# A change to a kernel

A Trainium2 kernel in raw Bass. Each change is traced through the code before it is run; then its result is given, and at the end why.

## The inputs

From the reference program:

~~~python
D_MODEL = 1024
BATCH = 1
SEQ = 512
DEPTH = 1
DEC_BATCH = 8
DEC_SEQ = 4
PAST_LEN = 2048
PAGE_SIZE = 128
SSD_HEADS = 8
SSD_HEAD_DIM = 64
SSD_INNER = SSD_HEADS * SSD_HEAD_DIM
SSD_GROUPS = 2
SSD_STATE = 128
SSD_CONV = 4
SSD_CHUNK = 128
CONV_DIM = SSD_INNER + 2 * SSD_GROUPS * SSD_STATE
ATT_HEADS = 8
ATT_HEAD_DIM = 64
ATT_INNER = ATT_HEADS * ATT_HEAD_DIM
IDX_HEADS = 8
IDX_DIM = 64
TOPK_MAX = 256
Q_BLOCK = 128
N_BUCKETS = 32
MAX_DISTANCE = 128
MEM_TOKENS = 256
MEM_HEADS = 4
MEM_HEAD_DIM = 128
MEM_INNER = MEM_HEADS * MEM_HEAD_DIM
PEER_HEADS = 8
PEER_KEYS = 128
PEER_EXPERTS = PEER_KEYS * PEER_KEYS
PEER_HALF = 128
PEER_QDIM = 2 * PEER_HALF
PEER_TOPK = 16
PEER_BLOCK = 128
MIX_WIDTH = SSD_INNER + ATT_INNER
IN_SPLITS = (SSD_INNER, CONV_DIM, SSD_HEADS, ATT_INNER, ATT_INNER, ATT_INNER, IDX_HEADS * IDX_DIM, IDX_DIM, IDX_HEADS)
IN_COLS = sum(IN_SPLITS)
ALPHA = (2.0 * DEPTH) ** 0.25
BETA = (8.0 * DEPTH) ** -0.25
LN_EPS = 1e-5
~~~

The reference program's inputs, by name, type and shape:

~~~text
x_prompt: float32 [1, 512, 1024]
mem_prompt: float32 [1, 256, 1024]
x_sample: float32 [8, 4, 1024]
cache_k: float32 [161, 128, 8, 64]
cache_v: float32 [161, 128, 8, 64]
cache_kidx: float32 [161, 128, 64]
cache_mem_k: float32 [8, 256, 4, 128]
cache_mem_v: float32 [8, 256, 4, 128]
state_ssm: float32 [8, 8, 64, 128]
state_conv: float32 [8, 3, 1024]
page_table: int32 [8, 16]
w_in: float32 [1024, 3664]
conv_w: float32 [4, 1024]
conv_b: float32 [1024]
dt_bias: float32 [8]
a_log: float32 [8]
d_skip: float32 [8]
ssd_norm_w: float32 [512]
rel_bias: float32 [32, 8]
w_out: float32 [1024, 1024]
ln1_g: float32 [1024]
ln1_b: float32 [1024]
w_cq: float32 [1024, 512]
w_ck: float32 [1024, 512]
w_cv: float32 [1024, 512]
w_co: float32 [512, 1024]
ln2_g: float32 [1024]
ln2_b: float32 [1024]
peer_wq: float32 [1024, 2048]
peer_subkeys: float32 [8, 2, 128, 128]
peer_u: float32 [16384, 1024]
peer_v: float32 [16384, 1024]
ln3_g: float32 [1024]
ln3_b: float32 [1024]
~~~

## The kernel

This version passes the check below. Parts that the changes do not touch are left out, as marked.

~~~python
import itertools
from contextlib import ExitStack
import numpy as np
import concourse.bass as bass
from concourse import mybir
F32 = mybir.dt.float32
F32R = mybir.dt.float32r
I32 = mybir.dt.int32
U32 = mybir.dt.uint32
ALU = mybir.AluOpType
ACT = mybir.ActivationFunctionType
AX_X = mybir.AxisListType.X
P = 128
D = 1024
KD = D // P
SEQ, NB, TS = 512, 8, 4
NS = NB * TS
NT = SEQ + NS
HALF = NT // 2
NTILE = SEQ // P + 1
STILE = NTILE - 1
H, HD = 8, 64
CONV = 1024
NPAGE, PAGE = 16, 128
PAST = NPAGE * PAGE
# ... lines 26 to 28 left out
MH, MD, MEM = 4, 128, 256
PH, NKEYS, TOPK = 8, 128, 16
ALPHA = 2.0 ** 0.25
EPS = 1e-5
NOT_SELECTED = -1e30
NOT_CAUSAL = -2e38
# ... lines 35 to 42 stand in the diff
SAME_AT = sum(n for _, n in ATT_CONST[:[n for n, _ in ATT_CONST].index("same_token")])
VEC = {}
_at = 0
# ... lines 46 to 49 left out
CONSTS = 13
def rows(t):
    return P if t < STILE else NS
def cols(t):
    return slice(t * P, t * P + rows(t))
# ... lines 55 to 60 left out
    def __call__(self, ins, sem=None):
        sem = self.own if sem is None else sem
        self.count_up(ins, sem)
        self.eng.wait_ge(sem, self.count[id(sem)])
class Ctx:
    def __init__(self, nc, A):
        self.nc, self.A = nc, A
        self.stack, self.sems = ExitStack(), []
        self.psum = self.stack.enter_context(nc.psum_tensor("psum", [P, 8, 512], F32))
        self.bank = [self.psum[:, i] for i in range(8)]
    def pair(self, i):
        return self.psum[:, 2 * i:2 * i + 2, 0:HALF]
    def keep(self, stack, name, shape, side="left"):
        return stack.enter_context(self.nc.sbuf_tensor(name, shape, F32, side=side))
    def sem(self, name, software_dma=False):
        s = self.nc.alloc_semaphore(name)
        if not software_dma:
            self.sems.append(s)
        return s
# ... lines 80 to 94 left out
KIDX_SP = 3
def mask_of(c, t):
    return c.mixedT[:, 4:5 + t, cols(t)]
# ... lines 98 to 106 left out
def load_kidx(c, eng, first, end, arrived):
    for n in range(first, min(end, NB * NPAGE)):
        b, j = n // NPAGE, n % NPAGE
        half = slice(HD * (b % 2), HD * (b % 2) + HD)
        page = eng.value_load(c.ptab[0:1, n:n + 1], min_val=0, max_val=c.A["kidxT"].shape[0] - 1)
        eng.dma_start(c.kidx[half, b // 2, j * PAGE:(j + 1) * PAGE],
                      c.A["kidxT"][bass.ds(page, 1)].rearrange("a d n -> d (a n)")).then_inc(arrived, 16)
def stage_front(c):
    nc, A, bank = c.nc, c.A, c.bank
    RING = 3
    NROWS = (NB + 1) * (TS + 3)
    with ExitStack() as es:
# ... lines 119 to 121 left out
        z = sb("z", [P, NTILE, 512])
        xT = sb("xT", [P, KD, NT])
        wblk = sb("wblk", [P, RING, KD, P])
        wrow = c.kidx[:].rearrange("p (i r) n -> p i (r n)", i=2).rearrange("p i (k n) -> p i k n", k=KD)
        wsmall = sb("wsmall", [P, KD, NSMALL])
# ... lines 127 to 136 left out
        dtN, aN = sb("dtN", [P, NTILE, H]), sb("aN", [P, NTILE, H])
        negA = sb("negA", [P, H])
        u, w1, w2 = sb("sp_u", [P, NTILE, H]), sb("sp_1", [P, NTILE, H]), sb("sp_2", [P, NTILE, H])
# ... lines 140 to 149 left out
        aexp64 = segM[:].rearrange("p a h n -> p (a h n)")[0:NS, 0:H * HD].rearrange("p (h d) -> p h d", h=H)
# ... lines 151 to 161 left out
        names = ("const", "conv_in", "wsmall_in", "state_conv_in", "mem_in", "stT_in", "stN_in", "bias_in", "filled",
                 "emptied", "pad", "crow_st", "mem_st", "bias_st")
        f = {n: c.sem("front_" + n, n in ("const", "crow_st", "mem_st")) for n in names}
        x_in = [c.sem(f"x_in{k}") for k in range(KD)]
# ... lines 166 to 172 left out
                 "m_ready", "y_mm", "y_done", "rms_pre", "rms_sqrt", "yn_ready", "ynT_mm", "ynT_ev",
                 "xdd_ready", "st_mm", "h_ready", "ho_mm", "ho_ev", "ns_mm", "ns_ev", "eD_mm", "eD_done", "ctm",
                 "store")
# ... lines 176 to 189 stand in the diff
        slots += [("q", j, q) for j in range(1, 4) for q in range(2)]
        at = {name: g for g, name in enumerate(slots)}
        last_of = {b: max(g for n, g in at.items() if n[:2] == b) for b in blocks}
        def slot(name):
            return bank[6 + at[name] % 2]
        def by_head(ap, n, width=HD):
            return ap.unsqueeze(2).to_broadcast([n, H, width])
        with nc.Block() as block:
            @block.sync
            def _(sp):
                def weights(i):
                    kind, j = blocks[i]
                    if i >= RING:
                        sp.wait_ge(f["filled"], last_of[blocks[i - RING]] + 1)
# ... lines 204 to 210 stand in the diff
                    sp.dma_start(xT[:, k], A["xT"][:, k]).then_inc(x_in[k], 16)
                for i in range(RING):
                    weights(i)
# ... lines 214 to 225 left out
                sp.wait_ge(f["filled"], at[("crow", 1)] + 1)
# ... lines 227 to 229 left out
                sp.wait_ge(f["emptied"], at[("bias",)] + 1)
# ... lines 231 to 234 left out
                sp.wait_ge(f["filled"], at[("z", 4)] + 1)
# ... lines 236 to 241 left out
                sp.dma_start(A["ssm_p"].rearrange("(k p) n -> p k n", p=P), ssmo[:]).then_inc(s["store"], 16)
                sp.wait_ge(s["ns_ev"], NB)
                sp.dma_start(A["ssm_s"].rearrange("b (k p) n -> p b k n", p=P), stN).then_inc(s["store"], 16)
# ... lines 245 to 251 stand in the diff
            @block.tensor
            def _(pe):
                def take(name):
                    if at[name] >= 2:
                        pe.wait_ge(f["emptied"], at[name] - 1)
                    return slot(name)
                def project(kind, j):
                    i = blocks.index((kind, j))
                    pe.wait_ge(blk_in[i % RING], 16 * (i // RING + 1))
                    for q in range(2):
                        dst = take((kind, j, q))
                        for k in range(KD):
# ... lines 264 to 278 stand in the diff
                    if t == 0:
                        pe.wait_ge(row_in[i], 16)
                    for k in range(KD):
                        ins = nc.tensor.matmul(dst[0:rows(t)], xT[:, k, cols(t)], wrow[:, i, k],
                                               start=k == 0, stop=k == KD - 1)
                    ins.then_inc(f["filled"], 1)
                def bias_rows():
                    dst = take(("bias",))
                    pe.wait_ge(f["bias_in"], 32)
                    nc.tensor.matmul(dst[0:H, 0:3 * P], relb[:], onehot[:], start=True, stop=True
                                     ).then_inc(f["filled"], 1)
                def conv_rows(i):
                    dst = take(("crow", i))
                    pe.wait_ge(f["emptied"], at[("x", 7, 1)] + 1)
                    for j in range(4):
                        ins = nc.tensor.transpose(dst[0:NROWS, j * P:(j + 1) * P],
                                                  convin_s[:, 4 * i + j].rearrange("p b t -> p (b t)"), c.ident[:])
                    ins.then_inc(f["filled"], 1)
                def memory(j):
                    i = blocks.index(("mem", j))
                    pe.wait_ge(blk_in[i % RING], 16 * (i // RING + 1))
                    dst = take(("mem", j))
# ... lines 301 to 305 left out
                    ins.then_inc(f["filled"], 1)
                def memory_rows(j):
                    dst = take(("memrow", j))
                    pe.wait_ge(f["emptied"], at[("mem", j)] + 1)
                    src = c.mkT[:, j] if j < MH else mvT[:, j % 2]
                    for m in range(2):
                        ins = nc.tensor.transpose(dst[:, m * P:(m + 1) * P], src[:, m * P:(m + 1) * P], c.ident[:])
                    ins.then_inc(f["filled"], 1)
                def key_rows(j):
                    dst = take(("krow", j))
                    pe.wait_ge(f["emptied"], at[("k", min(j, 3), 1)] + 1)
                    if j < 4:
                        for t in range(STILE):
                            ins = nc.tensor.transpose(dst[:, t * P:(t + 1) * P], c.kT[:, j, cols(t)], c.ident[:])
                    else:
                        for i in range(4):
                            ins = nc.tensor.transpose(dst[0:NS, i * P:(i + 1) * P], c.kT[:, i, SEQ:NT], c.ident[:])
                    ins.then_inc(f["filled"], 1)
                def turn(t):
                    if t:
                        pe.wait_ge(s["h_ready"], t)
                    for k in range(6):
                        dst = bank[0][0:rows(t), k * P:(k + 1) * P] if k < 4 else \
                            bank[1][0:rows(t), (k - 4) * P:(k - 3) * P]
                        ins = nc.tensor.transpose(dst, xbcT[k][:, cols(t)], c.ident[:])
                    ins.then_inc(s["tr_mm"], 1)
                def sums(t):
# ... lines 333 to 340 left out
                    for g in range(2):
                        ins = nc.tensor.matmul(bank[5][0:n, 256 + g * n:256 + (g + 1) * n], xbcT[4 + g][:, cols(t)],
                                               xbcT[6 + g][:, cols(t)], start=True, stop=True)
                    ins.then_inc(s["cum_mm"], 1)
                def outputs(t):
# ... lines 346 to 349 left out
                    for h in range(H):
                        ins = nc.tensor.matmul(bank[4][0:n, h * HD:(h + 1) * HD], M[0:n, h, 0:n],
                                               xd[0:n, h * HD:(h + 1) * HD], start=True, stop=True)
# ... lines 353 to 360 left out
                    elif t:
                        for g in range(2):
                            ins = nc.tensor.matmul(bank[0][0:n, g * 256:(g + 1) * 256], xbcT[6 + g][:, cols(t)],
# ... lines 364 to 371 left out
                def turn_back(t):
                    n = rows(t)
                    pe.wait_ge(s["yn_ready"], t + 1)
                    for k in range(4):
                        ins = nc.tensor.transpose(bank[4][:, k * n:(k + 1) * n], y[0:n, k * P:(k + 1) * P],
                                                  c.ident[0:n, 0:n])
                    ins.then_inc(s["ynT_mm"], 1)
                def new_states():
                    pe.wait_ge(s["h_ready"], STILE)
                    for k in range(4):
                        ins = nc.tensor.transpose(bank[3][:, k * P:(k + 1) * P], hT[:, k * P:(k + 1) * P], c.ident[:])
                    ins.then_inc(s["ho_mm"], 1)
                    pe.wait_ge(s["xdd_ready"], NTILE)
# ... lines 385 to 396 left out
                def token_scores(t):
                    nk = (t + 1) * P
                    for h in range(H):
                        n, half = t * H + h, slice(HD * (h % 2), HD * (h % 2) + HD)
                        if n >= 2:
# ... lines 402 to 412 stand in the diff
                turn(0)
                sums(0)
                wide_rows("z", 0)
# ... lines 416 to 444 left out
                    new_state(b)
                wide_rows("v", 4)
                for b in range(5, NB):
# ... lines 448 to 456 stand in the diff
                project("k", 1)
                key_rows(0)
                token_scores(2)
                project("k", 2)
                key_rows(1)
                project("k", 3)
                key_rows(2)
                project("q", 0)
# ... lines 465 to 467 left out
                for j in range(1, 4):
                    project("q", j)
            @block.scalar
            def _(act):
                link = Link(act, a_own)
                def empty(name, pairs):
                    act.wait_ge(f["filled"], at[name] + 1)
                    for n, (dst, src) in enumerate(pairs):
                        ins = nc.scalar.activation(dst, src, ACT.Copy)
                    ins.then_inc(f["emptied"], 1)
                def conv_input(j):
                    src = slot(("x", j, 0))
                    empty(("x", j, 0), [(convin_p[:, j, 3:3 + HALF], src[:, 0:HALF])])
                    src, n = slot(("x", j, 1)), SEQ - HALF
                    empty(("x", j, 1), [(convin_s[:, j, 0:NB, 3:3 + TS],
                                         src[:, n:HALF].rearrange("p (b t) -> p b t", b=NB)),
                                        (convin_s[:, j, NB, TS:TS + 3], src[:, n - 3:n]),
                                        (convin_p[:, j, 3 + HALF:3 + SEQ], src[:, 0:n])])
# ... lines 486 to 491 left out
                def gate(t):
# ... lines 493 to 495 left out
                    act.wait_ge(f["filled"], at[("z", t)] + 1)
                    nc.scalar.activation(z[0:n, t], slot(("z", t))[0:n], ACT.Silu).then_inc(f["emptied"], 1)
                def value(t):
                    empty(("v", t), [(c.v[0:rows(t), t], slot(("v", t))[0:rows(t)])])
                def halves(kind, j, dst):
                    for q in range(2):
                        empty((kind, j, q), [(dst[:, q * HALF:(q + 1) * HALF], slot((kind, j, q))[:, 0:HALF])])
                def memory(j):
                    if j >= MH + 2:
                        act.wait_ge(f["filled"], at[("memrow", j - 2)] + 1)
                    if j == MH:
                        act.wait_ge(conv_done, 2 * KD)
                    empty(("mem", j), [(c.mkT[:, j] if j < MH else mvT[:, j % 2], slot(("mem", j))[:, 0:MEM])])
                def memory_rows(j):
                    dst = (mko if j < MH else c.mv)[:, :, (j % MH) * P:(j % MH + 1) * P]
                    empty(("memrow", j), [(dst, slot(("memrow", j))[:, 0:MEM].rearrange("p (m n) -> p m n", m=2))])
                def conv_rows(i):
                    empty(("crow", i), [(crow[:, i * 512:(i + 1) * 512], slot(("crow", i))[0:NROWS])])
                def key_rows(j):
# ... lines 515 to 517 left out
                    empty(("krow", j), [(krow[0:n, j % 3], slot(("krow", j))[0:n])])
# ... lines 519 to 529 left out
                def turn_back(t):
                    n = rows(t)
                    act.wait_ge(s["ynT_mm"], t + 1)
                    nc.scalar.activation(c.mixedT[:, 0:4, cols(t)],
                                         bank[4][:, 0:4 * n].rearrange("p (k n) -> p k n", k=4),
                                         ACT.Copy).then_inc(s["ynT_ev"], 1)
                def relus(t):
                    nk = (t + 1) * P
                    for h in range(H):
                        n = t * H + h
                        act.wait_ge(idx_mm, n + 1)
                        if n >= 2:
# ... lines 542 to 552 stand in the diff
                link(nc.scalar.activation(u[:], w1[:], ACT.Exp), s["dt_e"])
                act.wait_ge(f["conv_in"], 32)
                for j in range(1, 8):
                    conv_input(j)
                    conv_output(j - 1)
                empty(("bias",), [(bias_row[:], slot(("bias",))[0:H, 0:3 * P])])
# ... lines 559 to 588 left out
                nc.scalar.activation(eD[:], bank[5][:, 64:64 + 4 * NB].rearrange("p (k b) -> p k b", k=4),
                                     ACT.Exp).then_inc(s["eD_done"], 1)
                for t in range(2, NTILE):
# ... lines 592 to 598 stand in the diff
                halves("k", 0, c.kT[:, 0])
                halves("k", 1, c.kT[:, 1])
                key_rows(0)
                relus(2)
                halves("k", 2, c.kT[:, 2])
                key_rows(1)
                halves("k", 3, c.kT[:, 3])
                key_rows(2)
                halves("q", 0, c.qT[:, 0])
# ... lines 608 to 610 left out
                for j in range(1, 4):
                    halves("q", j, c.qT[:, j])
            @block.vector
            def _(dve):
                V = nc.vector
                link = Link(dve, d_own)
                link(V.memset(convin_p[:, :, 0:3], 0.0), f["pad"])
# ... lines 618 to 624 stand in the diff
                for t in range(NTILE):
                    n = rows(t)
                    link(V.tensor_scalar(w1[0:n, t], dtN[0:n, t], -1.0, None, ALU.mult))
# ... lines 628 to 640 left out
                for t in range(NTILE):
# ... lines 642 to 646 left out
                for k in range(KD):
                    dve.wait_ge(f["emptied"], at[("x", k, 1)] + 1)
# ... lines 649 to 670 left out
                for t in range(NTILE):
# ... lines 672 to 721 left out
                    dve.wait_ge(f["emptied"], at[("z", t)] + 1)
# ... lines 723 to 742 left out
                def accumulate(t):
                    nk, sc = (t + 1) * P, score[t]
                    link(V.tensor_scalar(wi, c.small[:, t, S_WI:S_WI + H], H ** -0.5, None, ALU.mult))
# ... lines 746 to 764 left out
                pick_rounds(c, link, score[3], 3, 0, 8)
            @block.gpsimd
            def _(pool):
# ... lines 768 to 773 stand in the diff
                    pool.dma_start(A["conv_s"][b], crow[(TS + 3) * b + TS:(TS + 3) * (b + 1), :]).then_inc(f["crow_st"], 16)
                pool.wait_ge(f["emptied"], at[("memrow", 3)] + 1)
                pool.dma_start(A["memk_p"].rearrange("(k p) n -> p k n", p=P), mko).then_inc(f["mem_st"], 16)
                pool.wait_ge(f["emptied"], at[("memrow", 7)] + 1)
                pool.dma_start(A["memv_p"].rearrange("(k p) n -> p k n", p=P), c.mv[:]).then_inc(f["mem_st"], 16)
                pool.dma_start(A["kidx_p"].rearrange("(t p) n -> p t n", p=P),
                               c.small[:, 0:STILE, S_KI:S_KI + HD]).then_inc(store, 16)
                pool.dma_start(A["kidx_s"], c.small[0:NS, STILE, S_KI:S_KI + HD]).then_inc(store, 16)
                pool.wait_ge(f["emptied"], at[("v", STILE)] + 1)
# ... lines 783 to 785 left out
                load_kidx(c, pool, NB // 2 * NPAGE, (NB - 1) * NPAGE, c.ki_in_pool)
                pool.wait_ge(s["ns_ev"], NB)
                for j in range(5):
                    pool.wait_ge(f["emptied"], at[("krow", j)] + 1)
# ... lines 790 to 794 left out
                    if j == 0:
                        for lo in (0, HD):
                            pool.dma_start(c.swapped[lo:lo + HD],
                                           c.qiT[HD - lo:P - lo, :, SEQ:NT]).then_inc(c.swap_in, 16)
                    if j == 1:
                        load_kidx(c, pool, (NB - 1) * NPAGE, NB * NPAGE, c.ki_in_pool)
                    if j == 2:
                        load_kidx(c, pool, KIDX_SP * NPAGE, NB // 2 * NPAGE, c.ki_in_pool)
                pool.wait_ge(c.swap_in, 32)
# ... lines 804 to 807 left out
                pool.wait_ge(c.ki_in_pool, 16 * (NB - KIDX_SP) * NPAGE)
def stage_attention(c):
    nc, A, bank = c.nc, c.A, c.bank
# ... lines 811 to 815 left out
    NST = PAST // KS
# ... lines 817 to 821 left out
    with ExitStack() as es:
# ... lines 823 to 852 left out
        PTS = sb("PTS", [P, NPAGE + 1, P])
# ... lines 854 to 869 left out
        def slot(n):
            return kv_first[:, n % KV_RING] if n % KV_RING < 4 else kv_rest[:, n % KV_RING - 4]
        def arrived(n):
            return kv_in[n % KV_RING], 16 * UP * (n // KV_RING + 1)
        def unit(kind, i, b):
            return (kind * 2 * NST + i) * HB + b
        def used(i):
            return (z["log_mm"], i + 1 + i // NST) if i < 2 * NST else (v_used, i - 2 * NST + 1)
        def load_units(eng, parity, first, end):
            for n in range(first + parity, end, 2):
                i, b = n // HB, n % HB
                kind, g, q = i // (2 * NST), i // NST % 2, i % NST
                src = (A["kT_pages"], A["v_pages"])[kind]
# ... lines 883 to 886 left out
                for j in range(UP):
                    at = (g * HB + b) * NPAGE + q * UP + j
                    page = eng.value_load(pt[0:1, at:at + 1], min_val=0, max_val=src.shape[0] - 1)
                    eng.dma_start(slot(n)[:, j * 512:(j + 1) * 512],
                                  src[bass.ds(page, 1)].rearrange("a p n -> p (a n)")
                                  ).then_inc(kv_in[n % KV_RING], 16)
        NU = 4 * NST * HB
        with nc.Block() as block:
# ... lines 895 to 906 left out
            def _(pe):
                def qk(t, h):
                    n, half, nk = t * H + h, slice(HD * (h % 2), HD * (h % 2) + HD), (t + 1) * P
                    if n >= 2:
                        pe.wait_ge(s["logit"], t * H + h // 2 * 2)
                    nc.tensor.matmul(bank[h % 2][:, 0:nk], c.qT[half, h // 2, cols(t)],
                                     c.kT[half, h // 2, 0:nk], start=True, stop=True).then_inc(s["qk_mm"], 1)
                def attend(t, between):
                    def turn(h):
# ... lines 916 to 919 left out
                        for k in range(t + 1):
                            ins = nc.tensor.transpose(bank[2 + h % 2][:, k * P:(k + 1) * P],
                                                      E[:, h % 2, k * P:(k + 1) * P], c.ident[:])
                        ins.then_inc(s["tr_mm"], 1)
                    def pv(h):
                        pe.wait_ge(s["pt"], t * H + h + 1)
                        for k in range(t + 1):
                            ins = nc.tensor.matmul(bank[4][:, h * HD:(h + 1) * HD], PT[:, h % 2, k],
                                                   c.v[:, k, h * HD:(h + 1) * HD], start=k == 0, stop=k == t)
# ... lines 929 to 944 left out
                def turn_out(t):
                    pe.wait_ge(s["att"], t + 1)
                    pe.wait_ge(s["pt"], (t + 1) * H)
                    for k in range(4):
                        ins = nc.tensor.transpose(bank[2][:, k * P:(k + 1) * P], o[:, k * P:(k + 1) * P], c.ident[:])
# ... lines 950 to 960 left out
                def sample_scores():
                    pe.wait_ge(z["q_ready"], 1)
                    for g in range(2):
                        for q in range(NKC + 1):
# ... lines 965 to 967 left out
                            for i in range(2):
                                pair = 2 * g + i
                                w, rhs = (512, c.kidx[:, pair, q * 512:(q + 1) * 512]) if q < NKC else (
                                    NS, c.kiT[:, SEQ:NT])
                                ins = nc.tensor.matmul(bank[5 + n % 2][HD * i:HD * (i + 1), 0:w],
# ... lines 973 to 1102 left out
            def _(act):
# ... lines 1104 to 1133 left out
                def sample_scores():
                    for g in range(2):
                        for q in range(NKC + 1):
# ... lines 1137 to 1139 left out
                            nc.scalar.activation(LS[:, g, q * 512:q * 512 + w], bank[5 + n % 2][:, 0:w], ACT.Relu,
                                                 scale=HD ** -0.5).then_inc(z["relu"], 1)
# ... lines 1142 to 1201 left out
            def _(dve):
                V = nc.vector
                link = Link(dve, d_own)
                def sample_weights():
                    qi = qiS[:].rearrange("d r par (k two) t -> d par two k r t", two=2)
                    link(V.memset(qiS[:], 0.0))
                    for half in range(2):
                        for i in range(2):
                            lo = HD * i
                            src = (c.qiT[:, :, SEQ:NT] if i == half else c.swapped[:])[lo:lo + HD]
# ... lines 1212 to 1281 left out
                def sample_threshold():
# ... lines 1283 to 1286 left out
                    src, dst, d = Ma, Mb, stop_k // 2
                    while d:
# ... lines 1289 to 1292 left out
                        src, dst, d = dst, src, d // 2
# ... lines 1294 to 1355 left out
def stage_mix_memory(c):
    nc, A, bank = c.nc, c.A, c.bank
    mkT, mv_ = c.mkT, c.mv
    last = NTILE - 1
    with ExitStack() as es:
# ... lines 1361 to 1385 left out
        x_in, w_in = [c.sem(f"x_rows_in{i}") for i in range(2)], [c.sem(f"w_out_in{k}") for k in range(KD)]
# ... lines 1387 to 1390 left out
        with nc.Block() as block:
            @block.sync
            def _(sp):
                def rows_in(i):
                    src = A["x_rows"][i * P:(i + 1) * P] if i < last else A["x_rows"][SEQ:NT]
                    sp.dma_start(x[0:rows(i), i % 2], src).then_inc(x_in[i % 2], 16)
# ... lines 1397 to 1408 left out
                sp.wait_ge(s["mix"], NTILE)
# ... lines 1410 to 1413 left out
                sp.wait_ge(s["q_mm"], NTILE)
                for b in range(4, NB):
                    sp.dma_start(mvS[b], A["cmv"][b].rearrange("(k p) n -> p k n", p=P)).then_inc(s["mv_rest"], 16)
                sp.wait_ge(s["log_mm"], NTILE)
# ... lines 1418 to 1420 left out
            def _(pe):
# ... lines 1422 to 1446 left out
                def queries(i, transposed):
# ... lines 1448 to 1453 left out
                    pe.wait_ge(s["res1"], min(i + 2, NTILE))
# ... lines 1455 to 1471 left out
                def early_scores(j):
# ... lines 1473 to 1475 left out
                    else:
                        pe.wait_ge(s["res2"], NTILE)
# ... lines 1478 to 1507 left out
                def transpose_sample():
                    pe.wait_ge(s["exp"], NTILE)
# ... lines 1510 to 1513 left out
                def outs_sample():
                    pe.wait_ge(s["pt"], NTILE)
# ... lines 1516 to 1532 left out
                def outs(i):
                    n = rows(i)
                    pe.wait_ge(s["pt"], i + 1)
                    pe.wait_ge(s["res1"], min(i + 3, NTILE))
# ... lines 1537 to 1585 left out
            def _(act):
# ... lines 1587 to 1638 left out
                def weights_sample():
                    act.wait_ge(s["zero"], 1)
                    act.wait_ge(s["trp_mm"], NTILE)
                    for r in range(2):
                        dst, src = (a.rearrange("p m (g r n) -> p m g r n", g=4, r=2)[:, :, :, r]
# ... lines 1644 to 1646 left out
                def outs_sample():
                    act.wait_ge(s["rden"], 1)
                    act.wait_ge(s["o_mm"], NTILE)
# ... lines 1650 to 1671 left out
                act.wait_ge(s["q_mm"], NTILE)
# ... lines 1673 to 1684 left out
            def _(dve):
                V = nc.vector
                link = Link(dve, d_own)
                def norm1(i):
                    n = rows(i)
                    dve.wait_ge(x_in[i % 2], 16 * (i // 2 + 1))
# ... lines 1691 to 1740 left out
                dve.wait_ge(s["log_mm"], NTILE)
                link(V.reduce_max(mx[:, last % 2, 0:1], bank[6][:, 0:MEM], AX_X))
                link(V.tensor_scalar(mx[:, last % 2, 0:1], mx[:, last % 2, 0:1], -SCALE, None, ALU.mult), s["max"])
                dve.wait_ge(s["exp"], NTILE)
# ... lines 1745 to 1747 left out
class Router:
# ... lines 1749 to 1787 left out
    def rows_of(self, res, first, n, out):
        V, link, b, s = self.V, self.link, self.c.route, slice(first, first + n)
        link(V.scalar_tensor_tensor(b.idf[:, 0:n], res[:, 1, s], float(NKEYS), res[:, 0, s], ALU.mult, ALU.add))
        src = b.idf[:, 0:n]
# ... lines 1792 to 1806 left out
GS = 4
NG = NKEYS // GS
GR = GS + 1
def score_programs(c, room):
    nc, A, bank = c.nc, c.A, c.bank
# ... lines 1812 to 1931 left out
U_STEP = 4
# ... lines 1933 to 1969 left out
def stage_activate(c):
    nc, A, bank = c.nc, c.A, c.bank
    S, hH, hL = c.S, c.hH, c.hL
    with ExitStack() as es:
# ... lines 1974 to 2056 left out
        with nc.Block() as block:
# ... lines 2058 to 2166 left out
            def _(dve):
# ... lines 2168 to 2236 left out
                def route(p, st, i):
                    if p == 0:
                        slot = st * U_STEP + i
# ... lines 2240 to 2290 left out
def stage_experts(c):
    nc, A, bank = c.nc, c.A, c.bank
    with ExitStack() as es:
# ... lines 2294 to 2325 left out
        with nc.Block() as block:
            @block.sync
            def _(sp):
# ... lines 2329 to 2332 left out
                def body(r, b):
# ... lines 2334 to 2339 left out
                    src = A["acts"][g * GS:(g + 1) * GS] if r is None else A["acts"][bass.ds(g * GS, GS)]
                    sp.dma_start(a[p], src.rearrange("j p t -> p j t")).then_inc(G_in[p], 16)
                    for j in range(GS):
                        n = g * GS + j
                        sp.wait_ge(v_split, n + 1)
                        src = A["v_rows"][n:n + 1] if r is None else A["v_rows"][bass.ds(n, 1)]
                        sp.dma_start(v[j], src.rearrange("a p n -> p (a n)")).then_inc(v_in[j], 16)
# ... lines 2347 to 2354 left out
                sp.wait_ge(fin["store"], 16 * NTILE)
            @block.gpsimd
            def _(pool):
# ... lines 2358 to 2366 left out
                def body(r, b):
                    g, p = at(r, 2, b), b % 2
                    more = r is not None or b < NG - 1
                    if more:
                        src = ids[:, (g + 1) * GR:(g + 2) * GR] if r is None else ids[:, bass.ds(g * GR + GR, GR)]
                        nc.gpsimd.tensor_copy(idx[:, 1 - p], src).then_inc(idx_now, 1)
# ... lines 2373 to 2404 left out
            def _(dve):
# ... lines 2406 to 2462 left out
                for i, t in enumerate(FINAL):
# ... lines 2464 to 2474 left out
                    src = y0 if t == 0 else resid if t < STILE else c.psum[:, 6:8, :].rearrange("p q n -> p (q n)")
                    layer_norm(c, link, src, st, n, gb, out[:, t], fin["pre"], fin["sqrt"], i + 1, fin["out"])
# ... lines 2477 to 2512 left out
def build(nc, A, upto=99, dump=None):
    c = Ctx(nc, A)
    with c.stack, ExitStack() as right:
        c.ident = c.keep(c.stack, "ident", [P, P])
# ... lines 2517 to 2528 left out
        c.const = {"ident": c.ident, "iota": c.iota, "tri": c.tri, "low": c.low, "lowneg": c.lowneg, "ones": c.ones, "triS": c.triS, "lowS": c.lowS, "lowSneg": c.lowSneg, "onesS": c.onesS, "bsel": c.bsel, "bcol": c.bcol}
# ... lines 2530 to 2532 left out
        with ExitStack() as mid:
            c.mixedT = c.keep(mid, "mixedT", [P, KD, NT])
            with ExitStack() as att:
                c.qT = c.keep(att, "qT", [P, 4, NT])
                c.kT = c.keep(att, "kT", [P, 4, NT])
                c.qiT = c.keep(att, "qiT", [P, 4, NT])
                c.kiT = c.keep(att, "kiT", [P, NT])
                c.v = c.keep(att, "v", [P, NTILE, 512])
# ... lines 2541 to 2547 stand in the diff
                c.sc_last = c.keep(att, "scores_last", [P, SEQ])
                c.max8 = c.keep(att, "max8", [P, 8])
                c.kidx = c.keep(att, "kidx", [P, NB // 2, PAST], "right")
# ... lines 2551 to 2555 left out
            c.h = c.keep(right, "h", [P, NTILE, D], "right")
# ... lines 2557 to 2564 left out
        c.ids, c.dot = c.stack.enter_context(nc.sbuf_tensor("gather_ids", [P, NG, GR], U32)), c.keep(c.stack, "dots", [P, NG, GR])
# ... lines 2566 to 2587 left out
def shape_constants():
# ... lines 2589 to 2616 left out
    k["bucket_keys"] = onehot(np.concatenate([PAST + t - near[None, :], t - (np.arange(NS) % TS)[None, :]], 1)
# ... lines 2618 to 2629 left out
    k["head_mask"] = (HD ** -0.5 * (np.arange(H)[None, None, :] == 2 * np.arange(4)[None, :, None]
                                    + (np.arange(P) // HD)[:, None, None])).astype(f)
    k["out_mask"] = np.tile((hh[:, None] == (np.arange(512) // HD)[None, :]).astype(f), (half, 1))
# ... lines 2633 to 2639 left out
    k["att_const"] = np.concatenate([k.pop(n).reshape(P, w) for n, w in ATT_CONST], 1)
    return {n: np.ascontiguousarray(a) for n, a in k.items()}
def layouts(x):
    c = np.ascontiguousarray
    def chunks(w):
# ... lines 2645 to 2652 stand in the diff
    out = {
        "xT": chunks(c(xr.T)),
# ... lines 2655 to 2661 stand in the diff
        "conv_w": x["conv_w"].reshape(4, KD, P).transpose(2, 1, 0),
        "conv_b": x["conv_b"].reshape(KD, P).T,
        "state_ssmT": x["state_ssm"].reshape(NB, 512, P).transpose(2, 0, 1),
# ... lines 2665 to 2674 left out
        "w_out": chunks(x["w_out"]),
        "memT": chunks(c(x["mem_prompt"][0].T)),
        "w_ck": chunks(x["w_ck"]), "w_cv": chunks(x["w_cv"]), "w_cq": chunks(x["w_cq"]), "w_co": chunks(x["w_co"]),
        "cmkT": x["cache_mem_k"].transpose(0, 3, 2, 1),
        "cmv": x["cache_mem_v"].reshape(NB, MEM, 512),
        "wq_blk": chunks(x["peer_wq"]).reshape(P, KD, 2 * PH, P).transpose(2, 0, 1, 3),
# ... lines 2681 to 2687 left out
OUTPUTS = {
    "y_p": (SEQ, D), "y_s": (NS, D), "k_p": (SEQ, 512), "v_p": (SEQ, 512), "kidx_p": (SEQ, HD),
    "memk_p": (MEM, 512), "memv_p": (MEM, 512), "ssm_p": (512, P), "conv_p": (1, 3, CONV),
    "k_s": (NS, 512), "v_s": (NS, 512), "kidx_s": (NS, HD), "ssm_s": (NB, 512, P), "conv_s": (NB, 3, CONV),
}
SHAPES = {
    "y_p": (1, SEQ, D), "y_s": (NB, TS, D), "k_p": (1, SEQ, H, HD), "v_p": (1, SEQ, H, HD), "kidx_p": (1, SEQ, HD),
    "memk_p": (1, MEM, MH, MD), "memv_p": (1, MEM, MH, MD), "ssm_p": (1, H, HD, P), "conv_p": (1, 3, CONV),
    "k_s": (NB, TS, H, HD), "v_s": (NB, TS, H, HD), "kidx_s": (NB, TS, HD), "ssm_s": (NB, H, HD, P),
    "conv_s": (NB, 3, CONV),
}
def kernel(**inputs):
# ... lines 2700 to 2702 left out
    arrays, A = {}, {}
    for name, a in layouts({k: np.asarray(v) for k, v in inputs.items()}).items():
        arrays[f"in_{name}"] = a
        A[name] = nc.dram_tensor(f"in_{name}", a.shape, mybir.dt.from_np(a.dtype), kind="ExternalInput").ap()
    for name, shape in OUTPUTS.items():
        A[name] = nc.dram_tensor(f"out_{name}", shape, F32, kind="ExternalOutput").ap()
    A["gates"] = nc.dram_tensor("gate_table", [NG, P, GCOL], F32, kind="Internal").ap()
    A["acts"] = nc.dram_tensor("activation_table", [NKEYS, P, ND], F32, kind="Internal").ap()
# ... lines 2711 to 2713 left out
~~~

## The check

Each version is built for the chip and then run in the instruction-level simulator with its race detector on. The run must end, and the outputs must be finite and agree with the reference within bounds. A version can fail by a data race, a semaphore race, a deadlock, NaN or inf, wrong values, a read of memory that it has not written, or a refusal by the build. The simulator fills memory that was never written with NaN and refuses most reads of bytes that still belong to an earlier tile.

## Change 1, to the kernel above

~~~diff
--- before.py
+++ after.py
@@ -35,8 +35,8 @@
 PICKED = -3e38
 OFF_Z, OFF_XBC, OFF_DT, OFF_Q, OFF_K, OFF_V, OFF_QI, OFF_KI, OFF_WI = (
     0, 512, 1536, 1544, 2056, 2568, 3080, 3592, 3656)
-B_XBC, B_Q, B_K, B_QI, B_KI, NBLK = 0, 8, 12, 16, 20, 21
-S_DT, S_KI, S_WI, NSMALL = 0, 8, 72, 80
+B_XBC, B_Q, B_K, B_QI, NBLK = 0, 8, 12, 16, 20
+S_KI, S_DT, S_WI, NSMALL = 0, 64, 72, 80
 ATT_CONST = (("t_rows", TS), ("bucket_keys", 512 + NS), ("w_mask", 2 * NS), ("head_mask", 4 * H),
              ("expand_rows", 2 * P), ("out_mask", 512), ("t_sum", NB // 2 * TS), ("low_new", NS), ("lowneg_new", NS),
              ("same_token", P), ("earlier_part", P), ("t_sel", TS))
@@ -176,14 +176,14 @@
         s = {n: c.sem("ssd_" + n) for n in names}
         vec = lambda name, n=P: c.vecs[0:n, VEC[name][0]:VEC[name][0] + VEC[name][1]]
         blocks = [("x", j) for j in range(8)] + [("mem", j) for j in range(8)] + \
-            [("qi", j) for j in range(4)] + [("ki", 0)] + [("k", j) for j in range(4)] + [("q", j) for j in range(4)]
-        slots = [("small",)]
-        slots += [("x", j, q) for j in range(8) for q in range(2)]
+            [("qi", j) for j in range(4)] + [("k", j) for j in range(4)] + [("q", j) for j in range(4)]
+        slots = [("small", 0), ("small", 1), ("x", 0, 0), ("x", 0, 1), ("smallrow",)]
+        slots += [("x", j, q) for j in range(1, 8) for q in range(2)]
         slots += [("bias",), ("crow", 0), ("crow", 1), ("z", 0), ("mem", 0), ("mem", 1), ("memrow", 0)]
         for t in range(1, 4):
             slots += [("z", t), ("memrow", 2 * t - 1), ("mem", 2 * t), ("mem", 2 * t + 1), ("memrow", 2 * t)]
         slots += [("z", 4), ("memrow", 7)] + [("v", t) for t in range(NTILE)]
-        slots += [("qi", j, q) for j in range(4) for q in range(2)] + [("ki", 0, q) for q in range(2)]
+        slots += [("qi", j, q) for j in range(4) for q in range(2)]
         for j in range(4):
             slots += [("k", j, 0), ("k", j, 1)] + ([("krow", j - 1)] if j else [])
         slots += [("q", 0, 0), ("q", 0, 1), ("krow", 3), ("krow", 4)]
@@ -204,7 +204,7 @@
                     if kind == "mem":
                         src = A["w_ck" if j < MH else "w_cv"][:, :, (j % MH) * P:(j % MH + 1) * P]
                     else:
-                        src = A["w_blk"][{"x": B_XBC, "q": B_Q, "k": B_K, "qi": B_QI, "ki": B_KI}[kind] + j]
+                        src = A["w_blk"][{"x": B_XBC, "q": B_Q, "k": B_K, "qi": B_QI}[kind] + j]
                     sp.dma_start(wblk[:, i % RING], src).then_inc(blk_in[i % RING], 16)
                 sp.dma_start(wsmall[:], A["w_small"]).then_inc(f["wsmall_in"], 16)
                 for k in range(KD):
@@ -245,7 +245,7 @@
                 sp.wait_ge(c.pt_in, 16)
                 for i in range(19, len(blocks)):
                     weights(i)
-                    load_kidx(c, sp, 5 * (i - 19), min(5 * (i - 18), KIDX_SP * NPAGE), c.ki_in)
+                    load_kidx(c, sp, 6 * (i - 19), min(6 * (i - 18), KIDX_SP * NPAGE), c.ki_in)
                 sp.wait_ge(f["bias_st"], 16)
                 sp.wait_ge(c.ki_in, 16 * KIDX_SP * NPAGE)
                 sp.wait_ge(s["store"], 32)
@@ -264,15 +264,23 @@
                             ins = nc.tensor.matmul(dst[:, 0:HALF], wblk[:, i % RING, k],
                                                    xT[:, k, q * HALF:(q + 1) * HALF], start=k == 0, stop=k == KD - 1)
                         ins.then_inc(f["filled"], 1)
+                def small():
+                    dst = [take(("small", q)) for q in range(2)]
+                    pe.wait_ge(f["wsmall_in"], 16)
+                    for k in range(KD):
+                        pe.wait_ge(x_in[k], 16)
+                        for q in range(2):
+                            ins = nc.tensor.matmul(dst[q][0:NSMALL, 0:HALF], wsmall[:, k],
+                                                   xT[:, k, q * HALF:(q + 1) * HALF], start=k == 0, stop=k == KD - 1)
+                            if k == KD - 1:
+                                ins.then_inc(f["filled"], 1)
                 def small_rows():
-                    dst = take(("small",))
-                    pe.wait_ge(f["wsmall_in"], 16)
+                    dst = take(("smallrow",))
+                    pe.wait_ge(f["emptied"], at[("small", 1)] + 1)
+                    pe.wait_ge(f["const"], 16 * CONSTS)
                     for t in range(NTILE):
-                        for k in range(KD):
-                            if t == 0:
-                                pe.wait_ge(x_in[k], 16)
-                            ins = nc.tensor.matmul(dst[0:rows(t), t * NSMALL:(t + 1) * NSMALL], xT[:, k, cols(t)],
-                                                   wsmall[:, k], start=k == 0, stop=k == KD - 1)
+                        ins = nc.tensor.transpose(dst[0:rows(t), t * NSMALL:(t + 1) * NSMALL],
+                                                  c.kiT[0:NSMALL, cols(t)], c.ident[0:NSMALL, 0:NSMALL])
                     ins.then_inc(f["filled"], 1)
                 def wide_rows(kind, t):
                     dst, i = take((kind, t)), ("z", "v").index(kind)
@@ -402,11 +410,12 @@
                             pe.wait_ge(relu_done, n - 1)
                         nc.tensor.matmul(bank[h % 2][:, 0:nk], c.qiT[half, h // 2, cols(t)], c.kiT[half, 0:nk],
                                          start=True, stop=True).then_inc(idx_mm, 1)
+                small()
+                project("x", 0)
                 small_rows()
-                for j in range(8):
+                for j in range(1, 8):
                     project("x", j)
                 bias_rows()
-                pe.wait_ge(f["const"], 16 * CONSTS)
                 conv_rows(0)
                 conv_rows(1)
                 pe.wait_ge(xbc_ready, 2 * KD)
@@ -448,9 +457,9 @@
                     new_state(b)
                 for j in range(4):
                     project("qi", j)
-                project("ki", 0)
                 pe.wait_ge(s["ns_ev"], NB)
-                pe.wait_ge(f["emptied"], at[("ki", 0, 1)] + 1)
+                pe.wait_ge(f["emptied"], at[("qi", 3, 1)] + 1)
+                pe.wait_ge(c.ki_twice, 16)
                 token_scores(0)
                 token_scores(1)
                 project("k", 0)
@@ -542,11 +551,14 @@
                             act.wait_ge(relu_used, n - 1)
                         nc.scalar.activation(relu[:, h % 2, 0:nk], bank[h % 2][:, 0:nk], ACT.Relu,
                                              scale=HD ** -0.5).then_inc(relu_done, 1)
-                src = slot(("small",))
-                empty(("small",), [(c.small[:, 0:STILE], src[:, 0:STILE * NSMALL].rearrange("p (t n) -> p t n", t=STILE)),
-                                   (c.small[0:NS, STILE], src[0:NS, STILE * NSMALL:NTILE * NSMALL])])
+                for q in range(2):
+                    empty(("small", q), [(c.kiT[0:NSMALL, q * HALF:(q + 1) * HALF],
+                                          slot(("small", q))[0:NSMALL, 0:HALF])])
                 act.wait_ge(f["state_conv_in"], 16)
                 conv_input(0)
+                src = slot(("smallrow",))
+                empty(("smallrow",), [(c.small[:, 0:STILE], src[:, 0:STILE * NSMALL].rearrange("p (t n) -> p t n", t=STILE)),
+                                   (c.small[0:NS, STILE], src[0:NS, STILE * NSMALL:NTILE * NSMALL])])
                 act.wait_ge(f["const"], 16 * CONSTS)
                 act.wait_ge(s["dt_pre"], 1)
                 link(nc.scalar.activation(negA[:], vec("a_log"), ACT.Exp), s["dt_e"])
@@ -592,7 +604,6 @@
                     value(t)
                 for j in range(4):
                     halves("qi", j, c.qiT[:, j])
-                halves("ki", 0, c.kiT[:])
                 act.wait_ge(s["yn_ready"], NTILE)
                 relus(0)
                 relus(1)
@@ -618,7 +629,7 @@
                 link(V.memset(aN[:], 0.0))
                 link(V.memset(w1[:], 0.0))
                 dve.wait_ge(f["const"], 16 * CONSTS)
-                dve.wait_ge(f["emptied"], at[("small",)] + 1)
+                dve.wait_ge(f["emptied"], at[("smallrow",)] + 1)
                 for t in range(NTILE):
                     link(V.tensor_tensor(dtN[0:rows(t), t], c.small[0:rows(t), t, S_DT:S_DT + H],
                                          vec("dt_bias", rows(t)), ALU.add))
@@ -768,6 +779,8 @@
                 for name in c.const:
                     pool.dma_start(c.const[name][:], A["k_" + name]).then_inc(f["const"], 16)
                 pool.dma_start(c.vecs[:], A["vecs"].to_broadcast([P, NVEC])).then_inc(f["const"], 16)
+                pool.wait_ge(f["filled"], at[("smallrow",)] + 1)
+                pool.dma_start(c.kiT[HD:P], c.kiT[0:HD]).then_inc(c.ki_twice, 16)
                 pool.wait_ge(f["emptied"], at[("crow", 1)] + 1)
                 pool.dma_start(A["conv_p"][0], crow[NROWS - 3:NROWS, :]).then_inc(f["crow_st"], 16)
                 for b in range(NB):
@@ -2541,7 +2554,7 @@
                 c.small = c.keep(att, "small", [P, NTILE, NSMALL])
                 c.pt_in, c.ki_in = c.sem("page_table_in"), c.sem("ki_in")
                 c.ki_in_pool = c.sem("ki_in_pool", True)
-                c.swap_in = c.sem("qi_swap_in", True)
+                c.swap_in, c.ki_twice = c.sem("qi_swap_in", True), c.sem("ki_twice", True)
                 c.swapped = c.keep(att, "qi_swapped", [P, 4, NS])
                 c.bias_rows = nc.dram_tensor("bias_rows", [P, H * 3 * P], F32, kind="Internal").ap()
                 c.ptab = att.enter_context(nc.sbuf_tensor("ptab", [1, NB * NPAGE], I32))
@@ -2645,8 +2658,7 @@
         return c(w.reshape(-1, P, w.shape[1]).transpose(1, 0, 2))
     w_in = x["w_in"]
     cut = lambda at, n: w_in[:, at:at + n]
-    wt = np.concatenate([cut(OFF_XBC, CONV), cut(OFF_Q, 512), cut(OFF_K, 512), cut(OFF_QI, 512), cut(OFF_KI, HD),
-                         cut(OFF_KI, HD)], 1)
+    wt = np.concatenate([cut(OFF_XBC, CONV), cut(OFF_Q, 512), cut(OFF_K, 512), cut(OFF_QI, 512)], 1)
     xr = np.concatenate([x["x_prompt"].reshape(SEQ, D), x["x_sample"].reshape(NS, D)], 0)
     vec = {n: x[n].reshape(-1) for n in VEC if n != "bias_far"}
     vec["bias_far"] = x["rel_bias"][NBUCKET - 1]
@@ -2655,7 +2667,7 @@
         "x_rows": xr,
         "w_blk": c(chunks(wt).reshape(P, KD, NBLK, P).transpose(2, 0, 1, 3)),
         "w_row": np.stack([chunks(cut(OFF_Z, 512)), chunks(cut(OFF_V, 512))]),
-        "w_small": chunks(np.concatenate([cut(OFF_DT, H), cut(OFF_KI, HD), cut(OFF_WI, H)], 1)),
+        "w_small": chunks(np.concatenate([cut(OFF_KI, HD), cut(OFF_DT, H), cut(OFF_WI, H)], 1)),
         "vecs": np.concatenate([vec[n] for n in VEC])[None],
         "state_convT": np.pad(x["state_conv"].reshape(NB, 3, KD, P).transpose(3, 2, 0, 1),
                               ((0, 0), (0, 0), (0, 1), (0, TS))),
~~~

### Trace

1. Hunks in order.
- Constants: `B_KI` goes, `NBLK` 21 to 20; small columns become KI 0, DT 64, WI 72.
- `blocks` loses `("ki", 0)`; `slots` gains two small slots and `("smallrow",)`, loses two ki slots.
- `weights` drops the ki key; `load_kidx` steps 6 pages instead of 5.
- PE: new `small()` into banks 6 and 7; `small_rows` becomes five transposes of `c.kiT[0:80]`.
- PE order: small, x0, smallrow, x1 to x7; the `const` wait moves up.
- PE before `token_scores(0)`: waits qi 3 emptied and `ki_twice`.
- ACT: empties small into `c.kiT`, then x0, then smallrow into `c.small`; ki halves removed.
- DVE waits smallrow. Pool copies `c.kiT[0:64]` to `[64:128]`, incrementing `ki_twice`.
- `build` allocates `ki_twice`; `layouts` reorders `w_small` and shortens `wt`.

2. Host layout. `wt` has 1024 + 3*512 = 2560 columns, or 20 blocks of 128, equal to `NBLK`. Order XBC, Q, K, QI gives 0, 8, 12, 16 as the constants say. `w_small` is 64 + 8 + 8 = 80 columns, KI, DT, WI. The readers `S_DT:S_DT + H`, `S_WI:S_WI + H` and `S_KI:S_KI + HD` go by name, so they pick the right columns.

3. Slot numbers. small 0 and 1 are 0 and 1; x(0,0)=2, x(0,1)=3, smallrow=4, x(1,0)=5, x(1,1)=6. Banks are 6,7,6,7,6,7,6. Against the old list, later entries shift by +2, and after qi by 0, so parity is unchanged. PE fills in the order small 0, small 1, x00, x01, smallrow, x10; ACT empties in that same order. Both counters therefore count slots correctly.

4. Does `take` protect each bank? x00 waits emptied 1 (bank 6 drained), x01 waits 2, smallrow waits 3 (x00 drained), x10 waits 4 (x01), x11 waits 5 (smallrow). `take` for small 0 and 1 needs no wait, as they are first users. Each wait names exactly the previous tenant of the bank.

5. `small()` interleaves two accumulation groups over k. Do they clear each other's bits? The Trainium skill's PSUM page says a first matmul clears its own 2 KiB bank on the quadrants written. q=0 is bank 6 and q=1 is bank 7, each 272 fp32 columns (1088 bytes). The groups stay separate. The increments fall at k=7, q=0 then q=1, making filled 1 and 2. All eight `x_in` are waited here, before `project("x", 0)` reads xT, so the removed waits are replaced.

6. Transposes. Input `c.kiT[0:80, cols(t)]`, identity `[0:80, 0:80]`, output `dst[0:rows(t), t*80:(t+1)*80]`: 128 by 80 for t=0..3, 32 by 80 for t=4. The last column is 400, within one bank. Each output is overwritten rather than accumulated, so five starts in one bank lose only bits. ACT reads columns 0:320 on 128 rows and 320:400 on 32 rows, exactly what was written.

7. Who writes the transpose operands first? ACT writes `c.kiT[0:80]` in two halves, 0:272 and 272:544, covering NT=544. PE waits emptied at 1+1=2. The identity comes with `const`, 16*13; Pool issues 12 named constants plus vecs, 13 in all, before its new wait. The later conv_rows follows the earlier const wait on the same engine, so removing its own copy loses nothing.

8. Pool copy: can it overwrite rows 64 to 79 while PE still reads dt and wi there? `pool.wait_ge(f["filled"], at[("smallrow",)] + 1)` waits 5, which the last transpose raises on completion; the Trainium skill's TensorE page says matmuls complete in program order. PE alone raises `filled` in the visible code. The source rows 0:64 were written by ACT before emptied 2, which PE awaited. The write and both earlier accesses are ordered. Source and destination partitions are disjoint and both lie in SBUF.

9. Consumers of kiT. `token_scores` reads `c.kiT[half, 0:nk]` for both halves. PE waits `ki_twice` 16; the DMA page says the full 16 means all data landed, and this semaphore has one DMA. Rows 0:64 come from the older ACT writes. Attention reads `c.kiT[:, SEQ:NT]` in a later block, beyond PE's wait. qiT is covered by emptied at qi(3,1).

10. Cycles. ACT drains both small slots before `state_conv_in`, so x00 and x01 can finish and SP's `weights(3)`, waiting filled 4, can pass. x11 needs smallrow drained, which needs smallrow filled (const, emptied 3) and `conv_input(0)`, both upstream. DVE waits emptied 5; ACT reaches that before waiting `dt_pre`. Pool waits filled 5 only after the const DMAs. Some of SP's load order (214 to 225) is left out; no cycle shows in the printed lines.

11. Weight ring. Blocks now number 28; indices 0 to 19 keep their places, k becomes 20 to 23, q 24 to 27. `project` uses `blocks.index`, so arrivals match. For i=19 SP waits qi 0 filled, after all v rows, hence `kidx`, shared with `wrow`, is free. Pages: trips 19 to 26 load 6 each, 48; the ninth has first=48, end=48, none. The final wait 16*48 is met. With five it would have stopped at 45, so the 6 is needed.

12. Removed ki halves: ACT proceeds to `yn_ready` directly, and no printed wait names `("ki", ...)` any longer. Is `c.kiT` used as scratch early under another name? Views such as `mko` and `crow` are defined in omitted lines, so that is not decidable; no printed line aliases it. One more semaphore is allocated; the total is not printed.

13. Weighing: the riskiest access is the Pool copy over rows that held dt and wi. The wait for filled 5 closes it, and `ki_twice` closes its consumers. No fault stands in the printed lines; what remains is hidden aliasing of `kiT` or omitted SP order. A pass is forecast.

Verdict before the run: it passes the check (chance of passing: 85 in 100).

### Result

The version passed the check. It also gave the right result on a Trainium2 chip.

## Why change 1 passed

A near version deadlocked:

~~~text
DeadlockException: Deadlock detected!
simulate(): machine quiescent with 5 timeline(s) still parked — deadlock:
  The program has branches, so an instruction said to be still to come may never run.
  Core 0: SP is stuck at I-768 (EventSemaphore, just after kernel.py:112): ki_in (Sem101) is 720 and must be >= 768. Everything found on this core that adds to it has run; SP I-765 (DMACopy, kernel.py:112) is the last in program order.
[cut]
~~~

From that version to this one:

~~~diff
--- before.py
+++ after.py
@@ -246,5 +246,5 @@
                 for i in range(19, len(blocks)):
                     weights(i)
-                    load_kidx(c, sp, 5 * (i - 19), min(5 * (i - 18), KIDX_SP * NPAGE), c.ki_in)
+                    load_kidx(c, sp, 6 * (i - 19), min(6 * (i - 18), KIDX_SP * NPAGE), c.ki_in)
                 sp.wait_ge(f["bias_st"], 16)
                 sp.wait_ge(c.ki_in, 16 * KIDX_SP * NPAGE)
~~~

The easiest place to break was the page loading tied to the block list. Dropping `("ki", 0)` cuts `blocks` from 29 to 28, so `for i in range(19, len(blocks))` makes 9 trips instead of 10. The final wait, `sp.wait_ge(c.ki_in, 16 * KIDX_SP * NPAGE)`, still asks for 16 * 48 = 768. With 6 pages a trip, eight trips load 48 and the ninth loads none (first 48, end 48).

The near version kept 5 a trip: 9 * 5 = 45 pages, 45 * 16 = 720. Its message prints that, `ki_in` 720 against 768, with everything that adds to it already run. In the kernel before the change the tenth trip protected the factor 5: 10 * 5 = 50, clipped to 48. The deciding rule, that the trips times the step must cover the awaited pages, comes from the code; the message confirms it.

The other risk, the Pool copy over kiT rows 64 to 79, is held by `pool.wait_ge(f["filled"], at[("smallrow",)] + 1)`, raised by the last transpose, and its reader by `pe.wait_ge(c.ki_twice, 16)`. A version without those waits was not run.

The trace in hindsight. The forecast was right. Step 11 decided it: it counted 28 blocks and 9 trips, found 48 pages with a step of 6, and said that five "would have stopped at 45", which is the 720 that the near version's message prints. Steps 7 and 8 closed the copy: 12 constants plus vecs make 13, and filled 5 follows the last transpose. Steps 10 and 12 left open the unprinted SP order and a hidden alias of `kiT`; the pass and the correct chip result show that neither broke this version in those runs, without showing the left-out lines.

To carry over. When a change removes an entry from a list whose length also paces another load, multiply the new trip count by the per-trip amount and compare the product with the final wait.
